# A change to a kernel

A Trainium2 kernel in raw Bass. Each change is traced through the code before it is run; then its result is given, and at the end why.

## The inputs

From the reference program:

~~~python
D_MODEL = 1024
BATCH = 1
SEQ = 512
DEPTH = 2
DEC_BATCH = 8
DEC_SEQ = 1
PAST_LEN = 2048
PAGE_SIZE = 128
N_A = DEPTH // 2
N_B = DEPTH - N_A
PLE_DIM = 256
EPS = 1e-6
GLA_HEADS = 4
GLA_DK = D_MODEL // 2
GLA_DV = D_MODEL
GLA_HK = GLA_DK // GLA_HEADS
GLA_HV = GLA_DV // GLA_HEADS
GATE_RANK = 16
GATE_NORM = 16.0
CHUNK = 64
GLA_IN = 2 * GLA_DK + 2 * GLA_DV + GATE_RANK
SB_HEADS = 16
SB_HD = D_MODEL // SB_HEADS
SB_WIDTH = SB_HEADS * SB_HD
Q_BLOCK = 128
SB_BIAS_INIT = -8.0
kernel_name = 'yoco_gla_stickbreaking_step'
_drawn_inputs = setup_inputs
def setup_inputs(seed: int = 0) -> dict:
    key = jax.random.key(seed)
    ks = jax.random.split(key, 24)
    n_pages = PAST_LEN // PAGE_SIZE
    n_pool = (DEC_BATCH * n_pages * 5) // 4
    def nrm(k, shape, scale=1.0):
        return jax.random.normal(k, shape, jnp.float32) * scale
    perm = jax.random.permutation(ks[5], n_pool)[:DEC_BATCH * n_pages]
    page_table = perm.reshape(DEC_BATCH, n_pages).astype(jnp.int32)
    return {
        'x_prompt': nrm(ks[0], (BATCH, SEQ, D_MODEL)),
        'x_sample': nrm(ks[1], (DEC_BATCH, DEC_SEQ, D_MODEL)),
        'state_gla': nrm(ks[2], (N_A, DEC_BATCH, GLA_HEADS, GLA_HK, GLA_HV), 0.3),
        'cache_k': nrm(ks[3], (n_pool, PAGE_SIZE, SB_HEADS, SB_HD)),
        'cache_v': nrm(ks[4], (n_pool, PAGE_SIZE, SB_HEADS, SB_HD)),
        'page_table': page_table,
        'p_prompt': nrm(ks[6], (DEPTH, BATCH, SEQ, PLE_DIM)),
        'p_sample': nrm(ks[7], (DEPTH, DEC_BATCH, DEC_SEQ, PLE_DIM)),
        'g_pre': 1.0 + nrm(ks[8], (DEPTH, D_MODEL), 0.05),
        'w_ple_gate': nrm(ks[9], (DEPTH, D_MODEL, D_MODEL), D_MODEL ** -0.5),
        'w_ple_up': nrm(ks[10], (DEPTH, PLE_DIM, D_MODEL), 0.5 * PLE_DIM ** -0.5),
        'g_ple': 1.0 + nrm(ks[11], (DEPTH, D_MODEL), 0.05),
        'gla_w_in': nrm(ks[12], (N_A, D_MODEL, GLA_IN), D_MODEL ** -0.5),
        'gla_w_gk2': nrm(ks[13], (N_A, GATE_RANK, GLA_DK), GATE_RANK ** -0.5),
        'gla_b_gk': nrm(ks[14], (N_A, GLA_DK), 0.1),
        'gla_g_out': 1.0 + nrm(ks[15], (N_A, GLA_HV), 0.05),
        'gla_w_out': nrm(ks[16], (N_A, GLA_DV, D_MODEL), 0.5 * GLA_DV ** -0.5),
        'g_kv': 1.0 + nrm(ks[17], (D_MODEL,), 0.05),
        'w_kv': nrm(ks[18], (D_MODEL, 2 * SB_WIDTH), D_MODEL ** -0.5),
        'sb_w_in': nrm(ks[19], (N_B, D_MODEL, 2 * SB_WIDTH), D_MODEL ** -0.5),
        'sb_bias': SB_BIAS_INIT + nrm(ks[22], (N_B, SB_HEADS), 0.3),
        'sb_w_out': nrm(ks[20], (N_B, SB_WIDTH, D_MODEL), 0.5 * SB_WIDTH ** -0.5),
        'g_final': 1.0 + nrm(ks[21], (D_MODEL,), 0.05),
    }
def setup_inputs(seed=0):
    import zlib
    import numpy as np
    out = dict(_drawn_inputs(seed))
    spreads = {}
    factors = {'cache_k': 8.0,
     'cache_v': 7.744,
     'g_ple': 8.0,
     'gla_g_out': 4.168,
     'sb_w_in': 8.0,
     'sb_bias': 8.0,
     'sb_w_out': 7.562}
    for name, (base, spread) in spreads.items():
        noise = np.random.default_rng([zlib.crc32(name.encode()), seed]).standard_normal(out[name].shape)
        drawn = base * np.exp(spread * noise) if base else spread * noise
        out[name] = __import__('jax').numpy.asarray(drawn.astype(out[name].dtype))
    for name, factor in factors.items():
        out[name] = (out[name] * factor).astype(out[name].dtype)
    return out
~~~

## The kernel

This version passes the check below. Parts that the changes do not touch are left out, as marked.

~~~python
import concourse.bass as bass
from concourse import mybir
from contextlib import ExitStack
F32 = mybir.dt.float32
F32R = mybir.dt.float32r
BF16 = mybir.dt.bfloat16
I32 = mybir.dt.int32
ALU = mybir.AluOpType
ACT = mybir.ActivationFunctionType
AX = mybir.AxisListType
P = 128
D = 1024
KT = D // P
NP_TOK = 512
NS = 8
T = NP_TOK + NS
H2 = T // 2
TB = NP_TOK // P
PLE = 256
EPS = 1e-6
GH, HK, HV = 4, 128, 256
# ... lines 22 to 25 left out
SH, HD = 16, 64
NPG = 16
# ... lines 28 to 30 left out
SW = 32
# ... lines 32 to 34 left out
for _name, _n, _per in (("gk", 2, 1), ("q", 4, 1), ("k", 4, 1), ("v", 8, 1), ("g", 8, 1),
                        ("wo0", 8, 1), ("ple0", 8, 1), ("q1", 8, 1), ("g1", 8, 1), ("K", 8, 1), ("V", 8, 1),
                        ("wo1", 8, 1), ("ple1", 8, 1)):
    PHASES[_name] = (_j, _n, _m)
    _j += _n
    _m += 1 if _name == "gk" else _n * _per
NJOBS = _j
WITH_SAMPLES = ("g1", "K", "V", "wo1", "ple1")
UNSPLIT = ("wo0", "ple0", "q1", "g1")
GFINAL, GOUT, BGK, NVEC = 40, 48, 50, 54
X_SETS = ("A", "B", "A", "B", "B", "B", "A")
X_GAIN = (0, GOUT, 16, 8, 32, None, 24)
X_SPLIT = (0, 4, 5, 6)
S_STAGES = (("qk", 8), ("v", 8), ("g", 8), ("wo", 8), ("up", 2), ("ple", 8), ("q1", 8))
S_BLOCKS = [(name, k) for name, n in S_STAGES for k in range(n)]
S_FIRST = {name: sum(n for _, n in S_STAGES[:i]) for i, (name, _) in enumerate(S_STAGES)}
S_DONE = {name: S_FIRST[name] + n for name, n in S_STAGES}
S_BANK = {"qk": 2, "v": 6, "g": 2, "wo": 5, "up": 6, "ple": 7, "q1": 5}
S_WIDE = S_FIRST["q1"]
NSB = len(S_BLOCKS)
# ... lines 55 to 66 left out
SLOT_OF = [i % 8 if i < S_WIDE else (i - S_WIDE) % 4 for i in range(NSB)]
# ... lines 68 to 73 left out
for _e, _s in enumerate(SLOT_OF):
# ... lines 75 to 77 left out
QUAD = 4
PAIR_BUF, PAIR_TURN = {}, {}
for _p in range(1, NJOBS // 2):
    _first = PHASES[UNSPLIT[0]][0] // 2
    _native = _first <= _p < PHASES["K"][0] // 2
    PAIR_BUF[_p] = (1, 0, 2, 3)[(_p - _first) % 4] if _native else _p % 2
    PAIR_TURN[_p] = sum(b == PAIR_BUF[_p] for b in PAIR_BUF.values())
# ... lines 85 to 97 stand in the diff
    for name, (j0, n, m0) in PHASES.items():
        if j0 <= job < j0 + n:
            return name
    raise ValueError(job)
def tiles_through(job):
    if job < PHASES["q"][0]:
        return 1
    j0, _, m0 = PHASES[phase_of(job)]
# ... lines 106 to 111 left out
    return sum(not unsplit(j) for j in range(job + 1))
# ... lines 113 to 117 left out
    return sum(on_pool(i) for i in range(n))
# ... lines 119 to 122 left out
    return sum(on_act(i) for i in range(n))
# ... lines 124 to 133 left out
class Steps:
    def __init__(self, engine, sem):
        self.engine, self.sem, self.n = engine, sem, 0
    def did(self, ins):
        self.n += 1
        ins.then_inc(self.sem, 1)
    def wait(self):
        self.engine.wait_ge(self.sem, self.n)
    def then(self, ins):
        self.did(ins)
        self.wait()
def build(nc, x_prompt, x_sample, state_gla, cache_k, cache_v, page_table, p_prompt, p_sample,
# ... lines 146 to 148 left out
    with ExitStack() as ctx:
        top = [(nc.sbuf_base + 63) // 64 * 64]
        def at(name, shape, dt, offset):
            return nc.alloc_sbuf_tensor_at(name, shape, dt, offset=offset)
        def size(shape, dt=F32):
            n = 2 if dt == BF16 else 4
            for s in shape[1:]:
                n *= s
            return (n + 63) // 64 * 64
        def new(name, shape, dt=F32):
            t = at(name, shape, dt, top[0])
            top[0] += size(shape, dt)
            assert top[0] <= nc.sbuf_usable_end, (name, top[0] - nc.sbuf_usable_end)
            return t
        hT = new("hT", [P, KT, T])
# ... lines 164 to 171 stand in the diff
        rstd = new("rstd", [P, T])
        ident = new("ident", [P, P])
        ones = new("ones", [P, P])
        identb = new("identb", [P, P], BF16)
        maskneg = new("maskneg", [P, P], BF16)
# ... lines 177 to 179 left out
        hmask, gmask, smask = new("hmask", [P, SH]), new("gmask", [P, 8]), new("smask", [P, 2])
        biasrow = new("biasrow", [1, P])
        biasbc = new("biasbc", [P, SH])
        nbiasbc = new("nbiasbc", [P, SH])
# ... lines 184 to 196 left out
        offA = top[0]
# ... lines 198 to 216 left out
        offB = off_phase
# ... lines 218 to 247 left out
        q1T = new("q1T", [P, KT, NP_TOK])
        K1T = new("K1T", [P, KT, T])
        assert top[0] <= off_phase
        top[0] = offB + 2 * size([P, KT, T])
        g1T = new("g1T", [P, KT, T])
        off_V1 = top[0]
        V1 = new("V1", [P, TB, D])
        assert end_gla <= nc.sbuf_usable_end
        off_slots = nc.sbuf_usable_end // 64 * 64 - 4 * D * 4
        assert off_slots >= off_gla and off_slots + D * 4 >= top[0]
        slot += [at(f"slot{4 + i}", [P, D], F32, off_slots + (1 + i) % 4 * D * 4) for i in range(4)]
        w_lo_k0 = at("w_lo_k0", [P, 1024], F32R, off_work)[:]
        slot.append(work[:, 0:2, :].rearrange("p a b -> p (a b)")[:, 0:D])
        w_up1 = at("w_up1", [P, 2, D], F32, off_V1)
        pT1 = at("pT1", [P, 2, T], F32, off_V1 + size([P, 2, D]))
        pin1 = at("pin1", [P, TB, PLE], F32, offA)
        ps1 = at("ps1", [NS, PLE], F32, offA + size([P, TB, PLE]))
        ystage = at("ystage", [P, TB, D], F32, offB)
        ysrow = at("ysrow", [NS, D], F32, offB + size([P, TB, D]))
        zs = at("zs", [P, ZW], F32, off_zq)
        ob = at("ob", [P, D], F32, off_zq + size([P, ZW]))
        assert size([P, ZW]) + size([P, D]) <= offA - off_zq
# ... lines 270 to 280 stand in the diff
        bank = [pp[i // 2][:, i % 2, :] for i in range(8)]
        sA = {name: bank[b][:, 0:HV] for name, b in S_BANK.items()}
        sB, sC = bank[3], bank[2]
        def chunk_bank(c):
# ... lines 285 to 291 left out
        def S(name):
            if name not in sems:
                sems[name] = ctx.enter_context(nc.semaphore(name))
            return sems[name]
        block = ctx.enter_context(nc.Block())
        def weight_pair_source(p):
            name = phase_of(2 * p)
            o = (2 * p - PHASES[name][0]) * P
            w, c0 = {"q": (gla_w_in[0], 0), "k": (gla_w_in[0], 512), "v": (gla_w_in[0], 1024),
# ... lines 301 to 330 left out
        def last_tile(name):
            j0, n, _ = PHASES[name]
            return tiles_through(j0 + n - 1)
# ... lines 334 to 338 left out
        def _(sp):
# ... lines 340 to 348 left out
            def slot_free(e):
# ... lines 350 to 360 left out
                else:
                    sp.wait_ge(S("v_used"), (before - NSB - NPAGES) // QUAD + 1)
            def load_block(i):
                name, k = S_BLOCKS[i]
                w, c0 = {"qk": (gla_w_in[0], 0), "v": (gla_w_in[0], 1024), "g": (gla_w_in[0], 2048), "wo": (gla_w_out[0], 0),
                         "up": (w_ple_up[0], 0), "ple": (w_ple_gate[0], 0), "q1": (sb_w_in[0], 0)}[name]
                slot_free(i)
                sp.dma_start(slot[SLOT_OF[i]][:], w[k * P:(k + 1) * P, c0:c0 + D]).then_inc(S(f"slot_in{SLOT_OF[i]}"), 16)
# ... lines 369 to 377 left out
            def load_page(n):
# ... lines 379 to 381 left out
                if s == 8 and SLOT_TURN[NSB + n] == 1:
                    sp.wait_ge(S("sq_summed"), 3 * KT)
                    sp.wait_ge(S("mm"), tiles_through(PHASES["K"][0]))
                src = cache_k if n < NPAGES else cache_v
                sp.dma_start(slot[s][:], src[bass.ds(idx, 1)].rearrange("o t h d -> (o t) (h d)")).then_inc(S(f"slot_in{s}"), 16)
            def query_everywhere(b):
# ... lines 388 to 391 left out
                sp.dma_start(qb[:, b % 2, :], q_rows[b:b + 1, :].to_broadcast([P, D])).then_inc(S(f"qb_in{b % 2}"), 16)
            sp.wait_ge(S("ptab_in"), 16)
            for n in range(2 * NPAGES):
# ... lines 395 to 402 left out
                    query_everywhere(n // NPG + 1)
                if n == FEW + 4:
                    sp.wait_ge(S("o_mm"), GH)
# ... lines 406 to 412 stand in the diff
                sp.wait_ge(S("y_done"), b + 1)
                sp.dma_start(y_prompt[0, b * P:(b + 1) * P, :], ystage[:, b, :]).then_inc(S("results"), 16)
            sp.wait_ge(S("y_done"), TB // 2 + 1)
            sp.dma_start(y_sample[:, 0, :], ysrow[:, :]).then_inc(S("results"), 16)
# ... lines 417 to 419 left out
            sp.wait_ge(S("kv_ss"), 16 * 4)
# ... lines 421 to 424 left out
        def _(pool):
            own = Steps(pool, S("pool_steps"))
            own.then(nc.gpsimd.memset(ident[:], 0.0))
            nc.gpsimd.affine_select(out=ident[:], in_=ident[:], compare_op=ALU.not_equal, fill=1.0, base=0,
                                    pattern=[[-1, P]], channel_multiplier=1).then_inc(S("ident"), 1)
# ... lines 430 to 435 left out
            own.wait()
# ... lines 437 to 449 left out
            own.wait()
# ... lines 451 to 457 left out
            def sum_squares(n):
# ... lines 459 to 461 left out
                if n % KT == 0:
                    pool.wait_ge(S("kv_ss"), 64)
# ... lines 464 to 469 left out
            def multiply_pages(job):
                for n in pages_at(job):
                    if on_pool(n):
# ... lines 473 to 475 left out
                        nc.gpsimd.tensor_tensor(slot[s][:], slot[s][:], qb[:, (n // NPG) % 2, :],
                                                ALU.mult).then_inc(S("k_mul_pool"), 1)
            pool.wait_ge(S("s_used"), S_WIDE)
            nc.gpsimd.memset(attT[:], 0.0).then_inc(S("att_zero"), 1)
            for j in range(PHASES["v"][0], PHASES["K"][0]):
# ... lines 481 to 490 stand in the diff
        def _(act):
            own = Steps(act, S("act_steps"))
            def load_pair(p):
# ... lines 494 to 496 left out
                if (unsplit(2 * p) and p >= whole0 + 4) or (p >= 2 and not unsplit(2 * p) and unsplit(2 * p - 4)):
                    act.wait_ge(S("mm"), tiles_through(2 * (p - 4) + 1))
                elif PAIR_BUF[p] >= 2:
                    act.wait_ge(S("mm"), tiles_through(2 * whole0 - 1))
# ... lines 501 to 504 left out
            def split_hi(j):
# ... lines 506 to 512 left out
                if j >= 2:
                    act.wait_ge(S("mm"), tiles_through(PHASES["K"][0] - 3 if unsplit(j - 2) else j - 2))
                if j == 3:
                    act.wait_ge(S("w_split"), 2)
                raw, hi, _ = split_views(j)
                nc.scalar.copy(hi, raw).then_inc(S("w_hi"), 1)
                if j % 2 == 0 and j and j != PHASES["K"][0]:
                    load_pair(p + 1)
            def x_hi(n, src):
                g = x_gain(n)
                dst = x_whole(n) if n // KT in xn else x_parts(n)[0]
                if g is None:
                    nc.scalar.copy(dst, src).then_inc(S("x_hi"), 1)
                else:
                    nc.scalar.activation(dst, src, ACT.Copy, scale=g).then_inc(S("x_hi"), 1)
# ... lines 528 to 635 left out
            def sum_page(job):
                for n in filter(on_act, pages_at(job - 1)):
                    act.wait_ge(S("k_mul_pool"), pool_pages(n + 1))
                    b = n // NPG
                    for h in range(SH):
                        part = slot[SLOT_OF[NSB + n]][:, h * HD:(h + 1) * HD]
                        ins = nc.scalar.activation(part, part, ACT.Copy,
# ... lines 643 to 663 left out
            def o_rms(h):
                own.wait()
                cols = slice(TB * h, TB * h + TB)
# ... lines 667 to 681 left out
                    act.wait_ge(S("mm"), last_tile("g"))
# ... lines 683 to 720 left out
                act.wait_ge(S("evac"), tiles_through(j))
# ... lines 722 to 728 left out
            for u in range(8):
# ... lines 730 to 732 left out
                act.wait_ge(S("evac"), tiles_through(j))
# ... lines 734 to 743 left out
            def kv_tile(t):
# ... lines 745 to 752 left out
                if t % 4 == 0 and t:
                    act.wait_ge(S("kv_ss"), 16 * (t // 4))
                nc.scalar.copy(sqacc[0:NS, (t % 4) * P:(t % 4 + 1) * P], bank[5][0:NS, 0:P]).then_inc(S("kv_out"), 1)
                act.wait_ge(S("kv_out"), t + 1)
# ... lines 757 to 759 left out
                if t % 4 == 3:
                    out = (k_sample if t < 8 else v_sample)[:, 0].rearrange("b h d -> b (h d)")
                    c0 = (u - 3) * P
                    act.dma_start(out[:, c0:c0 + 512], sqacc[0:NS, 0:512]).then_inc(S("kv_ss"), 16)
                if t == 15:
                    act.dma_start(v_prompt[0].rearrange("(b p) h d -> p b (h d)", p=P), V1[:, :, :]).then_inc(S("v_st"), 16)
            def sample_sigmoids(g):
                act.wait_ge(S("z_t"), g + 1)
                c = slice(g * 512, (g + 1) * 512)
                nc.scalar.activation(scum[:, c], bank[SBANKS[g]], ACT.Sigmoid, bias=nbiascol[:], scale=-HD ** -0.5)
                nc.scalar.activation(ssig[:, c], bank[SBANKS[g]], ACT.Sigmoid, bias=biascol[:],
                                     scale=HD ** -0.5).then_inc(S("s1_sig"), 1)
            def sample_weights_out(g):
# ... lines 773 to 797 stand in the diff
                    loads_at(j)
                    sum_page(j)
                    if i == 7:
                        split_hi(j + 1)
                    act.wait_ge(S("evac"), tiles_through(j))
                    if i >= 2:
                        act.wait_ge(S("silu"), i - 1)
                    sigmoid_tile(16 + i, g1T[:, i, :], work[:, 2 + i % 2, :])
                    if i >= 4:
                        x_hi(4 * KT + 2 * i - 8, hT[:, 2 * i - 8, :])
                        x_hi(4 * KT + 2 * i - 7, hT[:, 2 * i - 7, :])
                    if i == 4:
                        for g in range(4):
                            sample_sigmoids(g)
                    if i == 6:
                        for g in range(4):
                            sample_weights_out(g)
# ... lines 815 to 850 stand in the diff
                act.wait_ge(S("evac"), tiles_through(j))
                if u == 0:
                    for c in range(2):
                        embedding(c, 3 + c, pT1, bank[4 + c])
                        nc.scalar.copy(pT1[:, c, NP_TOK:T], bank[6 + c][:, 0:NS]).then_inc(S("p_out"), 1)
                x_hi(6 * KT + u, hT[:, u, :])
                square(3 * KT + u, hT[:, u, :])
            for u in range(8):
# ... lines 859 to 862 left out
                act.wait_ge(S("evac"), tiles_through(j))
# ... lines 864 to 866 left out
                if u:
# ... lines 868 to 870 left out
                    nc.scalar.copy(ysrow[:, k * P:(k + 1) * P], bank[7][0:NS, 0:P]).then_inc(S("y_out"), 1)
# ... lines 872 to 875 left out
            nc.scalar.activation(ytok[0:NS, TB:TB + 1], ysum[0:NS, TB:TB + 1], ACT.Sqrt, bias=epsc[0:NS],
                                 scale=1.0 / D).then_inc(S("y_root"), 1)
            act.wait_ge(S("y_rstd"), 2)
            act.wait_ge(S("y_last"), 1)
            for b in range(TB // 2, TB):
                nc.scalar.activation(ystage[:, b, :], ystage[:, b, :], ACT.Copy,
                                     scale=ytok[:, b:b + 1]).then_inc(S("y_scaled"), 1)
                act.wait_ge(S("y_scaled"), b - TB // 2 + 1)
                act.dma_start(y_prompt[0, b * P:(b + 1) * P, :], ystage[:, b, :]).then_inc(S("results"), 16)
        @block.vector
        def _(dve):
            own = Steps(dve, S("dve_steps"))
            def split_lo(j):
                if j >= NJOBS or unsplit(j):
                    return
                dve.wait_ge(S("w_hi"), splits_through(j))
                raw, hi, lo = split_views(j)
                nc.vector.tensor_tensor(lo, raw, hi.bitcast(F32), ALU.subtract).then_inc(S("w_split"), 1)
            def x_lo(n, src):
                dve.wait_ge(S("x_hi"), n + 1)
                hi, lo = x_parts(n)
                g = x_gain(n)
                if g is None:
                    nc.vector.tensor_tensor(lo, src, hi.bitcast(F32), ALU.subtract).then_inc(S("x_ready"), 1)
                else:
                    nc.vector.scalar_tensor_tensor(lo, src, g, hi.bitcast(F32), ALU.mult,
                                                   ALU.subtract).then_inc(S("x_ready"), 1)
# ... lines 903 to 910 left out
                nc.vector.tensor_tensor(like(dst), src, like(rstd[:]), ALU.mult).then_inc(S("evac"), 1)
# ... lines 912 to 951 left out
            src, _ = product_of(0)
            nc.vector.tensor_tensor(sqacc[0:RANK, 0:NP_TOK], src[0:RANK], rstd[0:RANK, 0:NP_TOK], ALU.mult).then_inc(S("evac"), 1)
# ... lines 954 to 968 left out
                nc.vector.scalar_tensor_tensor(qT[:, h, :], src, HK ** -0.5, like(rstd[:]), ALU.mult, ALU.mult).then_inc(S("evac"), 1)
# ... lines 970 to 1037 left out
            def score_pages(job, part=0, parts=1):
                pages = pages_at(job - 1)
                for n in pages[len(pages) * part // parts:len(pages) * (part + 1) // parts]:
                    if on_act(n):
                        continue
                    at, b = slot[SLOT_OF[NSB + n]][:], n // NPG
# ... lines 1044 to 1065 left out
            def state_steps(h, chunks):
# ... lines 1067 to 1069 left out
                for c in chunks:
# ... lines 1071 to 1073 left out
                    if c == 0:
                        ins = nc.vector.tensor_copy(states[:, 0, :], kv)
                    else:
                        dve.wait_ge(S("st_step"), h * NCH + c)
                        ins = nc.vector.scalar_tensor_tensor(states[:, c, :], states[:, c - 1, :],
# ... lines 1079 to 1092 left out
                nc.vector.tensor_tensor(gT[:, u, :], src, work[:, 2 + u % 2, 0:NP_TOK], ALU.mult).then_inc(S("evac"), 1)
# ... lines 1094 to 1123 left out
                nc.vector.tensor_tensor(like(hT[:, u, :]), src, like(hT[:, u, :]), ALU.add).then_inc(S("evac"), 1)
# ... lines 1125 to 1163 left out
            def sample_gate(b):
                dve.wait_ge(S("sf_mm"), b + 1)
                both = g1T[:, :, NP_TOK + 2 * b:NP_TOK + 2 * b + 2]
                nc.vector.tensor_tensor(both, both, bank[6].rearrange("p (k s n) -> p k s n", k=KT, s=2)[:, :, :, 0],
                                        ALU.mult).then_inc(S("so1_used"), 1)
            for i in range(24):
# ... lines 1170 to 1179 left out
                if i < 8:
# ... lines 1181 to 1187 left out
                    nc.vector.tensor_tensor(g1T[:, u, :], g1T[:, u, :], work[:, 2 + u % 2, :], ALU.mult).then_inc(S("silu"), 1)
# ... lines 1189 to 1196 left out
                if i == 8:
                    own.did(nc.vector.tensor_reduce(hmask[:], ident[:].rearrange("p (g h) -> p h g", h=SH), AX.X, ALU.add))
                    own.then(nc.vector.tensor_reduce(gmask[:], ident[:].rearrange("p (g h) -> p g h", h=SH), AX.X, ALU.add))
                    nc.vector.tensor_reduce(smask[:], gmask[:].rearrange("p (g s) -> p s g", s=2), AX.X,
                                            ALU.add).then_inc(S("masks_s"), 1)
                if i == 4:
                    nc.vector.memset(scum[:, PAST:PAST + 1], 1.0)
                    dve.wait_ge(S("s1_sig"), 4)
                    own.then(nc.vector.tensor_tensor_scan(scum[:, PAST - 1::-1], scum[:, PAST - 1::-1],
                                                          ones[:, 0:1].to_broadcast([P, PAST]), 1.0, ALU.mult, ALU.mult))
                    nc.vector.tensor_tensor(ssig[:], ssig[:], scum[:, 1:PAST + 1], ALU.mult).then_inc(S("a_s"), 1)
            for i in range(2):
# ... lines 1209 to 1255 stand in the diff
                add_residual(j, u)
                x_lo(6 * KT + u, hT[:, u, :])
            for u in range(8):
                j = PHASES["ple1"][0] + u
# ... lines 1260 to 1264 left out
                nc.vector.tensor_scalar(g1T[:, u, :], hT[:, u, :], gcol[:, GFINAL + u:GFINAL + u + 1], None,
                                        ALU.mult).then_inc(S("y_t"), 1)
# ... lines 1267 to 1271 left out
            nc.vector.tensor_copy(ystage[:, :, D - P:D], bank[6].rearrange("p (b n) -> p b n", b=TB)).then_inc(S("y_last"), 1)
            nc.vector.tensor_copy(ysrow[:, D - P:D], bank[7][0:NS, 0:P]).then_inc(S("y_last"), 1)
            dve.wait_ge(S("y_rstd"), 2)
            dve.wait_ge(S("y_last"), 2)
            for b in range(TB // 2):
                nc.vector.tensor_scalar(ystage[:, b, :], ystage[:, b, :], ytok[:, b:b + 1], None,
                                        ALU.mult).then_inc(S("y_done"), 1)
            nc.vector.tensor_scalar(ysrow[:, :], ysrow[:, :], ytok[0:NS, TB:TB + 1], None, ALU.mult).then_inc(S("y_done"), 1)
        @block.tensor
        def _(pe):
            pe.wait_ge(S("consts"), 1)
            pe.wait_ge(S("vec_in"), 96)
            nc.tensor.transpose(bank[7][:, 0:NVEC], vrows[:, :], ident[0:NVEC, 0:NVEC]).then_inc(S("gcol_t"), 1)
# ... lines 1285 to 1292 left out
            def s_rows(name, hs, part=0, parts=1):
                n = dict(S_STAGES)[name]
                out = sA[name]
                for k in range(n * part // parts, n * (part + 1) // parts):
# ... lines 1297 to 1300 left out
                    for g in range(GH):
                        if name == "qk":
                            cols = w[:].rearrange("p (s h n) -> p h s n", s=2, h=GH)[:, g]
                            dst = out[SW * g:SW * (g + 1), :].rearrange("p (s n) -> p s n", s=2)
                        else:
                            cols, dst = w[:, g * HV:(g + 1) * HV], out[SW * g:SW * (g + 1), :]
                        last = nc.tensor.matmul(dst, x, cols, start=(k == 0), stop=(k == n - 1), skip_group_check=True)
                    last.then_inc(S("s_used"), 1)
            def product(j, x0, wait_x=False, tiles=range(KT)):
# ... lines 1310 to 1315 left out
                    pe.wait_ge(S("evac"), tiles_before(j))
# ... lines 1317 to 1332 left out
                _, wh, wl = split_views(j)
# ... lines 1334 to 1629 left out
            def kv_transposes(t):
                pe.wait_ge(S("evac"), PHASES["K"][2] + t + 1)
                if t:
                    pe.wait_ge(S("kv_out"), t)
                token_major(K1T[:, t, :] if t < 8 else work[:, 2 + t % 2, :], S("kv_t"))
            def sample_scores_back(g):
# ... lines 1636 to 1639 left out
                for c in range(4):
                    last = nc.tensor.transpose(bank[SBANKS[g]][:, c * P:(c + 1) * P], zall[:, g * 4 + c, :], ident[:])
                last.then_inc(S("z_t"), 1)
            def sample_weights_back(g):
                if g == 0:
                    pe.wait_ge(S("a_s"), 1)
                for c in range(4):
# ... lines 1647 to 1686 stand in the diff
                    n = (TB - kb) * P
                    for e in range(2):
                        h, r = 2 * i + e, e * HD
                        last = nc.tensor.matmul(bank[5][r:r + HD, kb * P:NP_TOK], V1[:, kb, h * HD:(h + 1) * HD],
                                                pat[e][:, AO[kb]:AO[kb] + n], start=(kb == 0), stop=(kb == TB - 1),
                                                skip_group_check=True)
                last.then_inc(S("o_p"), 1)
            def value_quad(m0):
                b, j0 = m0 // NPG, m0 % NPG
                e0 = NSB + NPAGES + m0
                for e in range(e0, e0 + QUAD):
                    pe.wait_ge(S(f"slot_in{SLOT_OF[e]}"), 16 * SLOT_TURN[e])
                if j0 == 0 and b and b % 2 == 0:
                    pe.wait_ge(S("so1_used"), b // 2)
                for t in range(2):
                    for g in range(QUAD):
                        c = ((j0 + g) * NS // 2 + b // 2) * ZC + b % 2 * SH
                        last = nc.tensor.matmul(pp[3][32 * g:32 * g + 32, t, :], zs[:, c:c + 32],
                                                slot[SLOT_OF[e0 + g]][:, t * 512:(t + 1) * 512],
                                                start=(j0 == 0 and b % 2 == 0), stop=(j0 == NPG - QUAD and b % 2 == 1),
                                                skip_group_check=True)
                last.then_inc(S("v_used"), 1)
# ... lines 1709 to 1716 left out
            for i in range(24):
# ... lines 1718 to 1726 left out
                    pe.wait_ge(S("zs_pad"), 1)
                if i >= 8:
                    if i > 8 and (i - 8) % PER_TWO == 0:
# ... lines 1730 to 1753 stand in the diff
            for c in range(2):
                embedded(pin1, c, 4 + c)
                nc.tensor.transpose(bank[6 + c][:, 0:NS], ps1[:, c * P:(c + 1) * P],
                                    ident[0:NS, 0:NS]).then_inc(S("pt"), 1)
# ... lines 1758 to 1767 left out
            pe.wait_ge(S("evac"), tiles_through(PHASES["ple1"][0] + 6))
# ... lines 1769 to 1795 left out
~~~

## The check

Each version is built for the chip and then run in the instruction-level simulator with its race detector on. The run must end, and the outputs must be finite and agree with the reference within bounds. A version can fail by a data race, a semaphore race, a deadlock, NaN or inf, wrong values, a read of memory that it has not written, or a refusal by the build. The simulator fills memory that was never written with NaN and refuses most reads of bytes that still belong to an earlier tile. The race detector takes semaphore waits and drains, with what follows from them, as order. Queue order serves between TensorE's matmuls and transposes, except in the row-tile case below; on another engine it does not order a compute instruction's write after an earlier compute instruction's read, whatever the distance. It also counts as data races, when nothing orders them, two engines on one PSUM bank and 32-partition quadrant, reads included; two matmuls from different row tiles of one tiling mode into one bank and quadrant; and two Pool instructions in which different Q7 cores both read or both write the same 16 partitions, the cores being counted from each operand's start partition. A wait on an engine's compute instruction covers its earlier compute instructions. Most reads of SBUF or PSUM bytes last written under another tensor's name are refused, padding included.

## Change 1, to the kernel above

~~~diff
--- before.py
+++ after.py
@@ -85,13 +85,15 @@
 assert PHASES[UNSPLIT[0]][0] // 2 % 2 == 1
 ZC = 3 * SH
 ZW = NPG * NS // 2 * ZC
-ZBANKS = ((1, 256, (1,)), (0, 512, (0, 2)), (2, 512, (3,)))
-ZB = {0: (0, 0), 2: (0, P), 1: (1, 0), 3: (2, 0)}
+HSTEPS = (((3,), (0, 2)), ((0, 2), (0, 2)), ((1,), (1, 5)))
+ZCOL = {0: 0, 2: P, 1: 0, 3: 0}
+SIG_AT = {(0, 0): 1, (0, 1): 2, (1, 0): 3, (2, 0): 4, (1, 1): 5, (2, 1): 6}
+PAIRS = SH // 2
 PSEG = {0: 0, 2: 128, 1: 512, 3: 768}
 SEG = {0: 0, 2: 129, 1: 514, 3: 771}
 NZ = P * (1 + 2 + 3 + 4)
-PAIR_AT = {0: 2, 1: 3, 2: 4, 4: 5, 6: 6, 8: 7}
 AB = {0: (3, 0), 1: (4, 0), 3: (4, 384), 2: (1, 256)}
+AB_LAST = {0: (0, 0), 1: (2, 0), 3: (2, 384), 2: (1, 0)}
 AO = {0: 0, 1: 512, 3: 896, 2: 1024}
 SBANKS = (6, 7, 4, 5)
 def phase_of(job):
@@ -164,8 +166,7 @@
         off_raw = top[0]
         w_raw = new("w_raw", [P, 2, 2048])
         off_split = top[0]
-        w_hi = [new(f"w_hi{i}", [P, 1024], F32R) for i in range(2)]
-        w_lo = [new(f"w_lo{i}", [P, 1024], F32R) for i in range(2)]
+        w_hi, w_lo = zip(*[(new(f"w_hi{i}", [P, 1024], F32R), new(f"w_lo{i}", [P, 1024], F32R)) for i in range(2)])
         off_work = top[0]
         work = new("work", [P, 4, T])
         sqacc = new("sqacc", [P, T])
@@ -270,11 +271,12 @@
         ssig = at("ssig", [P, PAST], F32, off_zq + size([P, NPG, P]))
         scum = at("scum", [P, PAST + 1], F32, off_V1)
         pz = size([P, NZ + 4])
-        psig = [at(f"psig{i}", [P, NZ], F32, offB + i * pz) for i in range(2)]
+        psig_at = (offB, offB + pz, off_split + 8192, off_work + 2 * size([P, T]))
+        psig = [at(f"psig{i}", [P, NZ], F32, o) for i, o in enumerate(psig_at)]
+        assert pz <= 8192 and 2 * size([P, T]) + pz <= size([P, 4, T]) + size([P, T])
         pcum = [at(f"pcum{i}", [P, NZ + 4], F32, offB + (2 + i) * pz) for i in range(2)]
         pat = [at(f"pat{i}", [P, NZ], F32, offB + (4 + i) * pz) for i in range(2)]
         assert 6 * pz <= 2 * size([P, KT, T])
-        qz = [at(f"qz{i}", [P, 2, NP_TOK], F32, off_split + (0, 2, 1, 3)[i] * 4096) for i in range(4)]
         w_unsplit = [w_raw[:, 0, :], w_raw[:, 1, :]] + [at(f"w_unsplit{i}", [P, 2048], F32, off_split + i * 8192)[:] for i in range(2)]
         q_rows = nc.dram_tensor("q_rows", (NS, D), F32).ap()
         pp = [ctx.enter_context(nc.psum_tensor(f"pp{i}", [P, 2, 512], F32)) for i in range(4)]
@@ -406,7 +408,7 @@
                     sp.wait_ge(S("st_out"), 16 * GH)
                     sp.dma_start(w_up0[:, :, :], w_ple_up[0].rearrange("(k p) n -> p k n", p=P)).then_inc(S("up_in"), 16)
                 load_page(n)
-            sp.wait_ge(S("z_p"), len(ZBANKS) * SH)
+            sp.wait_ge(S("z_p"), 6 * PAIRS)
             sp.dma_start(pin1[:, :, :], p_prompt[1, 0].rearrange("(b p) d -> p b d", p=P)).then_inc(S("p1_in"), 16)
             sp.dma_start(ps1[:, :], p_sample[1, :, 0, :]).then_inc(S("p1_in"), 16)
             for b in range(TB // 2):
@@ -481,10 +483,6 @@
                 multiply_pages(j)
             pool.wait_ge(S("a_t"), 4)
             nc.gpsimd.memset(zs[:].rearrange("p (n k h) -> p n k h", k=3, h=SH)[:, :, 1], 0.0).then_inc(S("zs_pad"), 1)
-            for i in range(4):
-                pool.wait_ge(S("mm"), last_tile("V") - (1 if i < 2 else 0))
-                nc.gpsimd.memset(qz[i][HD:P, 0, :], 0.0)
-                nc.gpsimd.memset(qz[i][0:HD, 1, :], 0.0).then_inc(S("qz_zero"), 1)
             for n in range(3 * KT, 5 * KT):
                 sum_squares(n)
         @block.scalar
@@ -773,25 +771,25 @@
                 act.wait_ge(S("a_t"), g + 1)
                 nc.scalar.copy(zs[:, g * 16 * ZC:(g + 1) * 16 * ZC].rearrange("p (n k h) -> p n k h", k=3, h=SH)[:, :, 0:3:2],
                                bank[SBANKS[g]].rearrange("p (n k h) -> p n k h", k=2, h=SH)).then_inc(S("zs_out"), 1)
-            def head_sigmoids(h):
-                if h >= 2:
-                    act.wait_ge(S("at_t"), h - 1)
-                for e, (bk, cols, blocks) in enumerate(ZBANKS):
-                    act.wait_ge(S("z_p"), h * len(ZBANKS) + e + 1)
-                    for q in blocks:
-                        c0, n = ZB[q][1], (q + 1) * P
-                        nc.scalar.activation(pcum[h % 2][:, SEG[q]:SEG[q] + n], bank[bk][:, c0:c0 + n], ACT.Sigmoid,
-                                             bias=nbiasbc[:, h:h + 1], scale=-HD ** -0.5)
-                    p0 = PSEG[blocks[0]]
-                    nc.scalar.activation(psig[h % 2][:, p0:p0 + cols], bank[bk][:, 0:cols], ACT.Sigmoid,
-                                         bias=biasbc[:, h:h + 1], scale=HD ** -0.5).then_inc(S("sig_p"), 1)
-            def pair_queries(i):
-                if i < 4:
-                    act.wait_ge(S("mm"), last_tile("V") - (1 if i < 2 else 0))
-                else:
-                    act.wait_ge(S("z_p"), len(ZBANKS) * 2 * (i - 3))
-                nc.scalar.copy(qz[i % 4][0:HD, 0, :], q1T[0:HD, i, :])
-                nc.scalar.copy(qz[i % 4][HD:P, 1, :], q1T[HD:P, i, :]).then_inc(S("qz"), 1)
+            def sigmoids(p, e, x):
+                h = 2 * p + x
+                blocks, banks = HSTEPS[e]
+                if e == 0 and x == 0:
+                    if p:
+                        act.wait_ge(S("a_first"), p)
+                    if p >= 2:
+                        act.wait_ge(S("at_t"), 2 * (p - 1))
+                if e == 1 and p:
+                    act.wait_ge(S("a_p"), h - 1)
+                act.wait_ge(S("z_p"), 6 * p + 2 * e + x + 1)
+                z, A, C = bank[banks[x]], psig[2 * (p % 2) + x], pcum[x]
+                for q in blocks:
+                    c0, n = ZCOL[q], (q + 1) * P
+                    nc.scalar.activation(C[:, SEG[q]:SEG[q] + n], z[:, c0:c0 + n], ACT.Sigmoid,
+                                         bias=nbiasbc[:, h:h + 1], scale=-HD ** -0.5)
+                p0, cols = PSEG[blocks[0]], sum((q + 1) * P for q in blocks)
+                nc.scalar.activation(A[:, p0:p0 + cols], z[:, 0:cols], ACT.Sigmoid, bias=biasbc[:, h:h + 1],
+                                     scale=HD ** -0.5).then_inc(S("sig_p"), 1)
             for i in range(24):
                 j = PHASES["g1"][0] + i
                 if i < 8:
@@ -815,36 +813,47 @@
                 if 8 <= i < 23:
                     split_hi(j + 1)
                 if i == 23:
-                    pair_queries(0)
-                    head_sigmoids(0)
+                    sigmoids(0, 0, 0)
+                    sigmoids(0, 0, 1)
                 if i >= KV_LAG + 8:
                     kv_tile(i - KV_LAG - 8)
             for t in range(16 - KV_LAG, 16):
                 kv_tile(t)
-            pair_queries(1)
             def head_weights(h):
                 act.wait_ge(S("at_t"), h + 1)
                 if h >= 2:
                     act.wait_ge(S("o_p"), h // 2)
-                nc.scalar.copy(pat[h % 2][:, 1024:1280], bank[1][:, 256:512])
-                nc.scalar.copy(pat[h % 2][:, 512:1024], bank[4])
-                nc.scalar.copy(pat[h % 2][:, 0:512], bank[3]).then_inc(S("at_act"), 1)
-            for h in range(SH):
-                if h + 1 < SH:
-                    head_sigmoids(h + 1)
-                head_weights(h)
-                if h in PAIR_AT:
-                    pair_queries(PAIR_AT[h])
-                if h == 12:
-                    act.wait_ge(S("z_p"), len(ZBANKS) * 12)
+                at = AB_LAST if h == SH - 1 else AB
+                for kb, n in ((2, 256), (1, 512), (0, 512)):
+                    bk, c0 = at[kb]
+                    ins = nc.scalar.copy(pat[h % 2][:, AO[kb]:AO[kb] + n], bank[bk][:, c0:c0 + n])
+                    if kb == 2:
+                        ins.then_inc(S("at_b1"), 1)
+                ins.then_inc(S("at_act"), 1)
+            act.wait_ge(S("kv_ss"), 64)
+            for p in range(PAIRS + 1):
+                if 0 < p < PAIRS:
+                    sigmoids(p, 0, 0)
+                    sigmoids(p, 0, 1)
+                if p:
+                    head_weights(2 * p - 2)
+                if p < PAIRS:
+                    for x in range(2):
+                        sigmoids(p, 1, x)
+                        sigmoids(p, 2, x)
+                if p == PAIRS - 2:
                     split_hi(PHASES["wo1"][0])
-            act.wait_ge(S("o_p"), SH // 2)
+                if p:
+                    head_weights(2 * p - 1)
+            act.wait_ge(S("so1_used"), NS // 2)
+            act.wait_ge(S("u1_out"), KT - 1)
+            for i in range(KT - 1):
+                x_hi(5 * KT + i, g1T[:, i, :])
+            act.wait_ge(S("o_p"), PAIRS)
             act.wait_ge(S("v_st"), 16)
             act.dma_start(w_up1[:, :, :], w_ple_up[1].rearrange("(k p) n -> p k n", p=P)).then_inc(S("up_in"), 16)
-            act.wait_ge(S("so1_used"), NS // 2)
             act.wait_ge(S("u1_out"), KT)
-            for i in range(KT):
-                x_hi(5 * KT + i, g1T[:, i, :])
+            x_hi(6 * KT - 1, g1T[:, KT - 1, :])
             for u in range(8):
                 j = PHASES["wo1"][0] + u
                 split_hi(j + 1)
@@ -1209,47 +1218,60 @@
                 for q in range(TB):
                     c = SEG[q] + (q + 1) * P
                     own.did(nc.vector.memset(pcum[i][:, c:c + 1], 1.0))
-            def head_scans(h):
-                C = pcum[h % 2]
-                for e, (_, _, blocks) in enumerate(ZBANKS):
-                    dve.wait_ge(S("sig_p"), h * len(ZBANKS) + e + 1)
-                    for q in blocks:
-                        n, s = (q + 1) * P, SEG[q]
-                        rev = C[:, s + n - 1:s - 1:-1] if s else C[:, n - 1::-1]
-                        own.did(nc.vector.tensor_tensor_scan(rev, rev, ones[:, 0:1].to_broadcast([P, n]), 1.0,
-                                                             ALU.mult, ALU.mult))
-            def head_products(h):
-                A, C = psig[h % 2], pcum[h % 2]
-                own.wait()
-                for q in range(TB):
+            def scans(x, blocks):
+                C = pcum[x]
+                for q in blocks:
+                    n, s = (q + 1) * P, SEG[q]
+                    rev = C[:, s + n - 1:s - 1:-1] if s else C[:, n - 1::-1]
+                    own.did(nc.vector.tensor_tensor_scan(rev, rev, ones[:, 0:1].to_broadcast([P, n]), 1.0,
+                                                         ALU.mult, ALU.mult))
+            def products(p, x, blocks):
+                A, C = psig[2 * (p % 2) + x], pcum[x]
+                for q in blocks:
                     n, s = (q + 1) * P, SEG[q]
                     a = A[:, PSEG[q]:PSEG[q] + n]
                     last = nc.vector.tensor_tensor(a, a, C[:, s + 1:s + n + 1], ALU.mult)
-                last.then_inc(S("a_p"), 1)
+                return last
+            def first_blocks(p):
+                for x in range(2):
+                    dve.wait_ge(S("sig_p"), 6 * p + SIG_AT[0, x])
+                    scans(x, (3,))
+                own.wait()
+                products(p, 0, (3,))
+                products(p, 1, (3,)).then_inc(S("a_first"), 1)
+            def other_blocks(p, x):
+                dve.wait_ge(S("sig_p"), 6 * p + SIG_AT[1, x])
+                scans(x, (0, 2))
+                dve.wait_ge(S("sig_p"), 6 * p + SIG_AT[2, x])
+                scans(x, (1,))
+                own.wait()
+                products(p, x, (0, 2, 1)).then_inc(S("a_p"), 1)
             def gate_pair(i):
                 dve.wait_ge(S("o_p"), i + 1)
                 nc.vector.tensor_tensor(g1T[:, i, 0:NP_TOK], bank[5], g1T[:, i, 0:NP_TOK], ALU.mult).then_inc(S("u1_out"), 1)
             sample_rows(1)
-            head_scans(0)
+            first_blocks(0)
             sample_gate(1)
-            head_products(0)
-            for h in range(SH):
-                if h == 8:
+            for p in range(PAIRS):
+                if p == PAIRS // 2:
                     sample_rows(2)
-                if h % 2 == 0 and h:
-                    gate_pair(h // 2 - 1)
-                if h + 1 < SH:
-                    head_scans(h + 1)
-                    if h == 8:
-                        sample_gate(2)
-                    head_products(h + 1)
-                if h == 12:
+                if p:
+                    first_blocks(p)
+                if p == PAIRS // 2:
+                    sample_gate(2)
+                if p >= 2:
+                    gate_pair(p - 2)
+                other_blocks(p, 0)
+                other_blocks(p, 1)
+                if p == PAIRS - 2:
                     split_lo(PHASES["wo1"][0])
             sample_rows(3)
-            gate_pair(SH // 2 - 1)
+            gate_pair(PAIRS - 2)
             sample_gate(3)
-            for i in range(KT):
+            for i in range(KT - 1):
                 x_lo(5 * KT + i, g1T[:, i, :])
+            gate_pair(PAIRS - 1)
+            x_lo(6 * KT - 1, g1T[:, KT - 1, :])
             for u in range(8):
                 j = PHASES["wo1"][0] + u
                 split_lo(j + 1)
@@ -1647,40 +1669,56 @@
                     j = g * 4 + c
                     last = nc.tensor.transpose(bank[SBANKS[g]][:, c * P:(c + 1) * P], ssig[:, j * P:(j + 1) * P], ident[:])
                 last.then_inc(S("a_t"), 1)
-            def scores(h):
-                i = h // 2
-                if h == 0:
-                    pe.wait_ge(S("evac"), last_tile("V"))
-                pe.wait_ge(S("qz"), i + 1)
-                pe.wait_ge(S("qz_zero"), min(i + 1, 4))
-                if h >= 2:
-                    pe.wait_ge(S("at_act"), h - 1)
-                for e, (bk, _, blocks) in enumerate(ZBANKS):
-                    if h:
-                        pe.wait_ge(S("sig_p"), (h - 1) * len(ZBANKS) + e + 1)
+            def scores(p, e):
+                blocks, banks = HSTEPS[e]
+                if e == 0:
+                    if p:
+                        pe.wait_ge(S("sig_p"), 6 * (p - 1) + SIG_AT[1, 1])
+                    else:
+                        pe.wait_ge(S("evac"), last_tile("V"))
+                if e == 1:
+                    pe.wait_ge(S("sig_p"), 6 * p + SIG_AT[0, 1])
+                if e == 2:
+                    if p:
+                        pe.wait_ge(S("sig_p"), 6 * p)
+                        pe.wait_ge(S("at_b1"), 2 * p - 1)
+                    else:
+                        pe.wait_ge(S("kv_out"), 16)
+                    if p >= 2:
+                        pe.wait_ge(S("u1_out"), p - 1)
+                for x in range(2):
                     for q in blocks:
-                        c0, n = ZB[q][1], (q + 1) * P
-                        nc.tensor.matmul(bank[bk][:, c0 + n - P:c0 + n], identb[:], maskneg[:],
+                        c1 = ZCOL[q] + (q + 1) * P
+                        nc.tensor.matmul(bank[banks[x]][:, c1 - P:c1], identb[:], maskneg[:],
                                          start=(q != 2), stop=False, skip_group_check=True)
-                    for q in blocks:
-                        c0, n = ZB[q][1], (q + 1) * P
-                        last = nc.tensor.matmul(bank[bk][:, c0:c0 + n], qz[i % 4][:, h % 2, q * P:(q + 1) * P],
-                                                K1T[:, i, 0:n], start=False, stop=True, skip_group_check=True)
-                    last.then_inc(S("z_p"), 1)
+                for q in blocks:
+                    c0, n = ZCOL[q], (q + 1) * P
+                    for x in range(2):
+                        r = x * HD
+                        ins = nc.tensor.matmul(bank[banks[x]][:, c0:c0 + n], q1T[r:r + HD, p, q * P:(q + 1) * P],
+                                               K1T[r:r + HD, p, 0:n], start=False, stop=True, skip_group_check=True)
+                        if q == blocks[-1]:
+                            ins.then_inc(S("z_p"), 1)
             def weights_back(h):
+                p, x = h // 2, h % 2
+                at = AB_LAST if h == SH - 1 else AB
                 pe.wait_ge(S("a_p"), h + 1)
-                if h:
+                if h and h < SH - 1:
                     pe.wait_ge(S("at_act"), h)
                 for kb in (0, 1, 3, 2):
-                    bk, c0 = AB[kb]
-                    if bk == ZBANKS[0][0] and h + 1 < SH:
-                        pe.wait_ge(S("sig_p"), (h + 1) * len(ZBANKS) + 1)
+                    bk, c0 = at[kb]
+                    if kb == 2 and x:
+                        if p + 1 < PAIRS:
+                            pe.wait_ge(S("sig_p"), 6 * (p + 1) + SIG_AT[2, 0])
+                        pe.wait_ge(S("at_b1"), h)
                     for q in range(kb, TB):
                         last = nc.tensor.transpose(bank[bk][:, c0 + (q - kb) * P:c0 + (q - kb + 1) * P],
-                                                   psig[h % 2][:, PSEG[q] + kb * P:PSEG[q] + (kb + 1) * P], ident[:])
+                                                   psig[2 * (p % 2) + x][:, PSEG[q] + kb * P:PSEG[q] + (kb + 1) * P], ident[:])
                 last.then_inc(S("at_t"), 1)
             def values(i):
                 pe.wait_ge(S("at_act"), 2 * i + 2)
+                if i + 1 < PAIRS:
+                    pe.wait_ge(S("sig_p"), 6 * (i + 1) + SIG_AT[2, 1])
                 if i:
                     pe.wait_ge(S("u1_out"), i)
                 for kb in range(TB):
@@ -1730,24 +1768,32 @@
                         sample_features((i - 8) // PER_TWO - 1)
                     value_quad(QUAD * (i - 8))
                 if i == 23:
-                    scores(0)
+                    scores(0, 0)
                     sample_features(1)
                 if i >= KV_LAG + 8:
                     kv_transposes(i - KV_LAG - 8)
             for t in range(16 - KV_LAG, 16):
                 kv_transposes(t)
-            for h in range(SH):
-                if h + 1 < SH:
-                    scores(h + 1)
-                if h == 0:
-                    pe.wait_ge(S("kv_out"), 16)
-                if h == 8:
+            for p in range(PAIRS):
+                if p:
+                    scores(p, 0)
+                if p >= 2:
+                    values(p - 2)
+                if p == PAIRS // 2:
                     sample_features(2)
-                weights_back(h)
-                value_quad(QUAD * (16 + h))
-                if h % 2:
-                    values(h // 2)
+                if p:
+                    weights_back(2 * p - 2)
+                scores(p, 1)
+                scores(p, 2)
+                value_quad(QUAD * (16 + 2 * p))
+                if p:
+                    weights_back(2 * p - 1)
+                value_quad(QUAD * (17 + 2 * p))
+            values(PAIRS - 2)
+            weights_back(SH - 2)
             sample_features(3)
+            weights_back(SH - 1)
+            values(PAIRS - 1)
             pe.wait_ge(S("so1_used"), NS // 2)
             pe.wait_ge(S("p1_in"), 32)
             pe.wait_ge(S("u1_out"), KT)
~~~

### Trace

1. Hunks in order.
 - Constants: HSTEPS gives score steps e=0 (block 3, banks 0/2), e=1 (blocks 0,2, banks 0/2), e=2 (block 1, banks 1/5). SIG_AT and AB_LAST are new.
 - Allocation: `w_hi`/`w_lo` are interleaved. `psig` grows to four buffers, two of them over split and work/sqacc bytes. `qz` goes.
 - sp: the pin1 load waits `z_p` 48.
 - Pool: the qz memsets go.
 - ACT: `sigmoids`, `head_weights` with `at_b1`, a new pair loop, seven `x_hi` moved ahead of the `o_p` wait.
 - DVE: `scans`, `products`, `a_first`, gating lagged by two pairs, seven `x_lo` ahead of the last `gate_pair`.
 - PE: `scores(p, e)` on 64-row operands, new waits in `weights_back` and `values`, a new loop order.

2. Are 64-row scores legal in their banks? x=0 (rows 0-63) writes only banks 0 and 1; x=1 (rows 64-127) writes only banks 2 and 5. Two row tiles of one mode never share a bank. Mask flags: e=0 writes 384:512 with start, then 0:512 with start=False, so 0:384 is overwritten and 384:512 is added. In e=1, q=0 starts and clears the bank, and q=2's mask lands on clear bits. e=2 starts at 128:256. The Trainium skill's clearing rule over a bank and quadrants gives the right sums.

3. `sig_p` counts: ACT issues (0,0),(0,1), then (1,0),(2,0),(1,1),(2,1), which are 1..6 as SIG_AT says. `scores(p,0)` waits 6(p-1)+5, so banks 0 and 2 are read out. `scores(p,1)` waits 6p+2. `scores(p,2)` waits 6p plus `at_b1` 2p-1, which covers the bank 1 read of head 2p-2, and `u1_out` p-1 for p>=2, which covers gate_pair(p-2) on bank 5. At p=0, `kv_out` 16 covers bank 5. Closed.

4. Bank 5 in `values`: in trip p, values(p-2) waits sig_p 6(p-1)+6 = 6p, so the x=1 block 1 scores are read, and `u1_out` p-2. Last trips: values(6) waits 48 and at_act 14; values(7) waits at_act 16 and u1_out 7. Ordered.

5. `weights_back`: h=2p-2 waits a_p 2p-1, hence sig_p of (2,0) of pair p-1; at_act h frees banks 3, 4, 1. Odd h waits the next pair's (2,0) and at_b1 h before bank 1. h=15 writes banks 0, 2, 1; a_p 16 implies sig_p 48 and at_b1 15 covers head 14's bank 1 read. No conflict.

6. Deadlock? In trip 2, ACT head_weights(2) needs o_p 1; PE runs values(0) before weights_back(2), needing at_act 2 and sig_p 12, both given by ACT's trip 1. ACT then needs a_p 3, from DVE other_blocks(1,0), which follows gate_pair(0) only in DVE's trip 2, so it is already past. At the tail, so1_used 4 needs gate_pair(6), sample_rows(3) and sample_features(3), all ahead of weights_back(15). No cycle in the printed lines.

7. psig reuse: pair p uses psig[2*(p%2)+x]; ACT waits at_t 2(p-1) for p>=2, so pair p-2 is transposed. pcum block 3 waits a_first p; the others wait a_p h-1 (2p-1, then 2p). Closed.

8. New psig places. pz = (1280+4)*4 = 5136, rounded to 5184. psig[2] covers off_split+8192..13312, now hi1 and part of lo1. Jobs up to K total 58, wo1 begins at 74, even; by parity split 74 uses hi0/lo0 (split_views is left out). Does split_hi(59), now at +8192, hit w_unsplit[3] of jobs 56/57 while its wait names only job 55? ACT already waited `evac` tiles_through(57) in trip i=7, so the matmuls are done. psig[3] starts at work+4224, past slot 8's 4096 bytes, and reaches sqacc; kv_ss 64 and kv_out 16 come first. Fine.

9. Which bytes do the moved `x_hi`/`x_lo` write? Index 5 is set "B" in X_SETS. x_parts is left out, but the layout pins the set: `top[0] = offB + 2 * size([P, KT, T])` reserves hi and lo, with g1T above and q1T/K1T below off_phase; ystage uses offB only when set A feeds ple1; pin1 sits at offA. So set B spans offB..offB+33280, two arrays of 16640 or sixteen tiles of 2080.

10. pat[0] is at offB+4*5184 = 20736..25856, pat[1] at 25920..31040. With hi then lo, lo tiles 0..6 cover 16640..31200, all of both pats. Interleaved, seven tile pairs cover 0..29120, again over both.

11. What orders DVE's `x_lo(5 * KT + i, ...)`, i<7, after PE's values(7) reading pat? x_lo waits `x_hi` n+1. ACT issues those x_hi after head_weights(15) (at_t 16), `so1_used` 4 and `u1_out` 7. at_t 16 is weights_back(15), before values(7) on PE. so1_used 4 comes from sample_features(3), also before it. u1_out 7 comes from gate_pair(6), after o_p 7. The only signal of values(7) is o_p 8, waited by ACT after the seven x_hi and by DVE in gate_pair(7) after the seven x_lo. Nothing orders the pair. The old code waited `u1_out` KT before every x_hi, hence o_p 8.

12. Do the x_hi writes race too? With hi first they cover 0..14560: psig[0], psig[1], pcum[0]. Pair 7 uses psig[2]/[3], and pcum was last read before a_p 16, so they are ordered. The hazard is in the lo half.

13. Weighing: banks, counters and the new psig aliases close. The unordered access is DVE's x_lo tile 1 or 2 onward (tile 2 at 20800..22880) against values(7)'s reads of pat[0], then pat[1]. Both start when head_weights(15) finishes, and the detector needs only the missing order. Wrong sums would be secondary. The remaining doubt is the unprinted placement of set B. Forecast: a data race in SBUF.

Verdict before the run: it fails with a data race (chance of passing: 14 in 100).

### Result

The version failed with a data race.

~~~text
RaceCondition: Single-core race (core 0)
WRITE(xb_lo_131) without proper synchronization with prior op READ(pat0_157) which is PE instruction #2991, but this WRITE is only synchronized with PE instructions through #2990.
Prior Instruction I-11157 :  PE Matmult wait:S[u1_out]>=7 out=[dt.float32@pp2_set+512:[[1024, 64], [1, 512]]] in=[dt.float32@pat0_157_set:[[1280, 128], [1, 512]], dt.float32@V1_135_set+896:[[4096, 128], [1, 64]]] start_tensor_calc=True stop_tensor_calc=False tile_size=(128, 64) tile_position=(0, 0) 
Current Instruction I-7336 : DVE TensorTensor wait:S[x_hi]>=42 out=[dt.float32r@xb_lo_131_set+520:[[4160, 128], [1, 520]]] in=[dt.float32@g1T_134_set+520:[[4160, 128], [1, 520]], dt.float32@xb_hi_130_set+520:[[4160, 128], [1, 520]]] op=AluOpType.subtract  update:S[x_ready]++1
~~~

## Trying a fix

Step 11 found it: the WRITE is DVE's `x_lo` with `i` = 1, after `x_hi` 42 alone; the READ, PE #2991, opens `values(7)`. Tiles 1 to 6 must follow `o_p` 8, which `gate_pair(7)` already awaits; tile 0 likely ends below `pat[0]` and stays early.

~~~diff
--- before.py
+++ after.py
@@ -1269,8 +1269,8 @@
             gate_pair(PAIRS - 2)
             sample_gate(3)
-            for i in range(KT - 1):
+            x_lo(5 * KT, g1T[:, 0, :])
+            gate_pair(PAIRS - 1)
+            for i in range(1, KT):
                 x_lo(5 * KT + i, g1T[:, i, :])
-            gate_pair(PAIRS - 1)
-            x_lo(6 * KT - 1, g1T[:, KT - 1, :])
             for u in range(8):
                 j = PHASES["wo1"][0] + u
~~~

`gate_pair(7)` waits `o_p` 8, raised by the last matmul of `values(7)`, so every later `x_lo` follows the reads of both `pat` buffers. The order and count of `x_ready` stay. No cycle appears: `values(7)` needs only `at_act` 16 and `u1_out` 7. Tile 0 should end at 18720, below `pat[0]` at 20736, if lo follows hi. The remaining risk is that left-out placement, or another aliasing fault hidden behind this one. Chance of passing: 84 in 100.

The patched version passed the check.

The run confirms that the delayed tiles cure the fault; it was not run on a chip. Six `x_lo` lose their place ahead of `gate_pair(7)`, while tile 0 and the seven early `x_hi` stay. Tile 0's early place rested on the left-out hi-then-lo layout; the run found no conflict. "Tiles 1 to 6 must follow `o_p` 8" holds only while set "B" shares bytes with `pat`.

## Why change 1 failed

A write on one engine and another engine's access to the same bytes need an order that semaphore waits or drains give; readiness of the source data gives none for the destination. The Trainium skill's architecture overview calls unsynchronised concurrent access to the same memory a real hazard, so a chip can get wrong attention outputs too (not run). Before the change, ACT waited `u1_out` `KT` ahead of all eight `x_hi(5 * KT + i, ...)`, and that count followed the last read of `pat`.

The trace in hindsight. The forecast was right, by the real cause. Step 11 decided it, with steps 9 and 10 giving the bytes. Step 9 left hi then lo or interleaved tiles open because `x_parts` is left out; the tensor names and the tile offset in the message, with the clash on `pat[0]` that it reports, now settle it as hi then lo.

Step 6 is false in "other_blocks(1,0), which follows gate_pair(0) only in DVE's trip 2": `other_blocks(1, 0)` runs in trip 1, before `gate_pair(0)` in trip 2. Its conclusion of no cycle still stands, and the patched version ran to its end.

Step 8 assigned jobs to buffers by parity with `split_views` left out; the passing run reported no conflict there but does not show the assignment itself.

To carry over. When writes are moved ahead of a wait, find every earlier access to the destination bytes, under any tensor's name, and check that some order still puts the writes after it, even if the source data is ready earlier.
